# A change to a kernel

A Trainium2 kernel in raw Bass. Each change is traced through the code before it is run; then its result is given, and at the end why.

## The inputs

From the reference program:

~~~python
D_MODEL = 2048
BATCH = 1
SEQ = 256
DEPTH = 1
GRID_W = 64
D_MIX = D_MODEL
NH_A = 4
DH_A = D_MIX // 2 // NH_A
W_A = NH_A * DH_A
NH_B = 8
DH_B = (D_MIX - W_A) // NH_B
W_B = NH_B * DH_B
CHUNK = 64
WIN_ROWS_MAX = 8
WIN_COLS = 16
D_FF = ((8 * D_MODEL // 3 + 255) // 256) * 256
CONV_W = 3
N_MOD = 6
N_GATES = 4 * NH_A
IN_SIZES = (W_A, W_A, W_A, W_A, N_GATES, W_B, W_B, W_B)
IN_COLS = sum(IN_SIZES)
IN_SPLITS = tuple(int(s) for s in np.cumsum(IN_SIZES)[:-1])
EPS = 1e-6
DEPTH_2 = 2
N_MIXERS = 2
N_A = (DEPTH_2 + N_MIXERS - 1) // N_MIXERS
N_B = DEPTH_2 // N_MIXERS
NORM_EPS = 1e-6
SGU_BLOCK = 128
SGU_WIDTH = 2 * D_MODEL
SGU_GROUPS = 16
SGU_GROUP_DIM = SGU_WIDTH // SGU_GROUPS
MLA_HEADS = 16
Q_LORA_RANK = 448
KV_LORA_RANK = 512
QK_NOPE_DIM = 128
QK_ROPE_DIM = 64
V_HEAD_DIM = 128
MLA_WIDTH = MLA_HEADS * V_HEAD_DIM
ROPE_THETA = 10000.0
Q_BLOCK = 128
_drawn_inputs = setup_inputs
def setup_inputs(seed=0):
    out = dict(first_inputs(seed))
    for name, value in second_inputs(seed + 1).items():
        if name != "x":
            out[name + "_2"] = value
    return out
def setup_inputs(seed=0):
    import zlib
    import numpy as np
    out = dict(_drawn_inputs(seed))
    spreads = {}
    factors = {'g_norm1': 8.0,
     'g_head_a': 8.0,
     'rpb': 8.0,
     'g_norm2': 8.0,
     'conv_b': 8.0,
     'ada_b_2': 3.246,
     'post_g_2': 2.752,
     'sgu_norm_g_2': 6.012,
     'sgu_b_s_2': 5.077,
     'mla_q_norm_g_2': 8.0,
     'mla_kv_norm_g_2': 3.817}
    for name, (base, spread) in spreads.items():
        noise = np.random.default_rng([zlib.crc32(name.encode()), seed]).standard_normal(out[name].shape)
        drawn = base * np.exp(spread * noise) if base else spread * noise
        out[name] = __import__('jax').numpy.asarray(drawn.astype(out[name].dtype))
    for name, factor in factors.items():
        out[name] = (out[name] * factor).astype(out[name].dtype)
    return out
~~~

## The kernel

This version passes the check below. Parts that the changes do not touch are left out, as marked.

~~~python
from contextlib import ExitStack
import concourse.bass as bass
import numpy as np
from concourse import mybir
F32 = mybir.dt.float32
F32R = mybir.dt.float32r
ALU = mybir.AluOpType
ACT = mybir.ActivationFunctionType
AX = mybir.AxisListType
P = 128
D = 2048
KC = D // P
T = 256
TT = T // P
# ... lines 15 to 41 left out
COLUMNS = {"ka": (8, 1), "qa": (8, 1), "oa": (8, 1), "qb": (8, 1), "kb": (8, 1), "w_out": (16, 1),
           "w_up0": (2 * FH, 1), "w_down0": (16, 2), "w_up1": (2 * FH, 1), "w_down1": (16, 2), "sgu_e": (6, 1), "sgu_u": (SC - 6, 1),
           "sgu_z": (SC, 1), "lat": (8, 1), "mla_z": (16, 1)}
TOKENS = {"va": 2, "vb": 2, "sgu_v": 8, "sgu_out": 4, "mla_v": 4, "mla_out": 4}
PARTS = {"mla_v": 1, "sgu_out": 8}
HALVED = ["ka", "qa", "qb", "kb", "oa", "w_up0", "w_up1", "sgu_u", "sgu_z", "lat", "mla_z"]
W_IN = ["ka", "qa", "va", "qb", "kb", "vb", "oa"]
STAGES = W_IN + ["w_out", "w_up0", "w_down0", "w_up1", "w_down1", "sgu_e", "sgu_v", "sgu_u", "sgu_z", "sgu_out", "lat", "mla_z",
                 "mla_v", "heads", "mla_out"]
NPIECES, NUSES, PBASE, UBASE, HBASE, TBASE, _q, _u, _h, _t = {}, {}, {}, {}, {}, {}, 0, 0, 0, 0
for _name in STAGES:
    PBASE[_name], UBASE[_name], HBASE[_name], TBASE[_name] = _q, _u, _h, _t
    if _name in COLUMNS:
        NPIECES[_name], NUSES[_name] = COLUMNS[_name][0] * COLUMNS[_name][1], COLUMNS[_name][0]
    elif _name in TOKENS:
        NPIECES[_name], NUSES[_name] = PARTS.get(_name, 4) * TOKENS[_name], TT * TOKENS[_name]
        _t += TOKENS[_name]
    else:
        NPIECES[_name], NUSES[_name] = MH, 0
    _q += NPIECES[_name]
    _u += NUSES[_name]
    _h += NUSES[_name] if _name in HALVED else 0
TOTAL = _q
STAGE_OF = [(n, j) for n in STAGES for j in range(NPIECES[n])]
SH1, SC1, GA1, SH2, SC2, GA2, S0, C0, G0, S1, C1, G1 = range(12)
UNITS = 2
UCOLS = D // UNITS
APIECES = 16
APIECE = D // P // APIECES * UCOLS
QUARTERS = 4
QCOLS = D // QUARTERS
FIRST_PIECES = QUARTERS * KC
K_PE = [[3, 6, 9, 12], [3, 6, 9, 12], [3, 6, 9, 12], [3, 6, 9]]
FIRST_LOADS = [KC + 3, 2 * KC - 1, 2 * KC + 3]
# ... lines 76 to 82 stand in the diff
             ("sgu_u", 0, 26, 20), ("sgu_z", 0, 32, 28), ("sgu_out", 0, 28, 24), ("mla_z", 0, 16, 16)]
ADA_AT, _p = {}, FIRST_PIECES
for _s, _j, _slots, _n in ADA_SPANS:
    for _i in range(_n):
        _at = PBASE[_s] + _j + _i * _slots // _n
        ADA_AT.setdefault(_at, []).append(_p)
        _p += 1
assert _p == 12 * UNITS * APIECES
FOLDS = [(GA1, 1), (SH2, 2), (GA2, 1), (S0, 2), (G0, 1), (S1, 2), (G1, 1)]
FOLD_UNITS = 6
BLOCK = 32
LINE = 16
HSTEP = PIECE + 4 * LINE
CENTRED = {("w_down0", 1), ("w_down1", 1)}
PCOL, _n = {}, 0
for _name, _cols in [("c", KC), ("c2", KC), ("bias", 12 * KC), ("g1", KC), ("ghead", 8), ("g2", KC),
                     ("conv", FC * 4), ("gfinal", KC), ("pre", 2 * KC), ("post", 2 * KC), ("gsgu", SC),
                     ("gq", 4), ("gkv", 4), ("bi", 1)]:
    PCOL[_name] = _n
# ... lines 102 to 107 left out
SUMS = {n: i + 1 for i, n in enumerate(["norm1", "norm2", "final", "finalg", "pre1", "kv", "q"])}
ROUGH = ["norm2", "pre0", "pre1"]
EARLY = {"w_up0": 6, "sgu_e": 6, "lat": 8}
EARLY_OF = {"w_up0": "norm2", "sgu_e": "pre0", "lat": "pre1"}
RW = 2 * T + 4 * LINE
ROUGH_AT = {11: range(0, 3), 12: range(3, 6), 13: range(6, 9), 14: range(9, 12), 15: range(12, 15)}
PARTS_OF = {"norm2": [range(0, 3), range(3, 6), range(6, 9), range(9, 12), range(12, 16), range(0)],
            "pre0": [range(0, 3), range(3, 6), range(6, 9), range(9, 12), range(12, 16), range(0)],
            "pre1": [range(0), range(0, 3), range(3, 5), range(5, 8), range(8, 10), range(10, 13), range(13, 16), range(0)]}
GAP_SPLITS = {"pre1": ("lat", 2)}
H_NORMS = ["norm1", "norm2", "pre0", "pre1"]
A_STEPS = {("va", 7): ("scores", 0), ("qb", 1): ("mix", 0), ("qb", 3): ("norm", 0),
           ("qb", 4): ("scores", 1), ("qb", 6): ("mix", 1), ("kb", 0): ("norm", 1),
           ("kb", 1): ("scores", 2), ("kb", 3): ("mix", 2), ("kb", 5): ("norm", 2),
           ("kb", 6): ("scores", 3), ("vb", 0): ("mix", 3), ("vb", 2): ("norm", 3)}
A_SQUARES = {("qb", 2): 0, ("qb", 7): 1, ("kb", 4): 2, ("vb", 1): 3}
B_WAVES = {("vb", 3): 0, ("vb", 4): 1, ("vb", 5): 2, ("vb", 7): 3, ("oa", 0): 4, ("oa", 1): 5, ("oa", 2): 6, ("oa", 3): 7,
# ... lines 125 to 133 left out
def build(nc, a):
    with ExitStack() as ctx:
# ... lines 136 to 146 left out
        def raw_(q, n):
            return raw[:, q % SLOTS, 0:n]
        def lo_(q, n):
            return w_lo[:, q % SLOTS, 0:n]
        def hi_(q, n):
            return w_hi[:, high_slot(q):high_slot(q) + n]
# ... lines 153 to 195 left out
        ka = work("ka", [P, 8, T], 0)
        qa = work("qa", [P, 8, T], 2048)
        an = qa
        va = work("va", [P, TT, 1024], 4096)
        mask_a = work("mask_a", [P, 2, 512], 6144)
        qb = work("qb", [P, 8, T], 7168)
        ob = qb
        kb = work("kb", [P, 8, T], 9216)
        vb = work("vb", [P, TT, 1024], 11264)
# ... lines 205 to 240 left out
        y_tok = work("y_tok", [P, TT, D], 8192)
        sq_out = work("sq_out", [P, WCOLS], 2048)
        diag = work("diag", [P, TT, P], 2560)
# ... lines 244 to 258 left out
        rough = {"norm2": [work("rough_up", [P, KC, 2 * T + 2 * LINE], 7184, F32R)],
                 "pre0": [at_("rough_sgu0", [P, KC - 2, RW], o_h + 3 * LINE, F32R), work("rough_sgu1", [P, 2, RW], 13360, F32R)],
                 "pre1": [work("rough_lat", [P, KC, RW], 7216, F32R)]}
        early_bias = {"norm2": work("early_bias_up", [P, 8], 7184 + 2 * T + 8),
                      "pre0": at_("early_bias_sgu", [P, 8], o_h + 3 * LINE + 2 * T + 8),
                      "pre1": work("early_bias_lat", [P, 8], 7216 + 2 * T + 8)}
# ... lines 265 to 279 left out
        hi_ready = sem("hi_ready")
        lo_ready = sem("lo_ready")
        piece_done = sem("piece_done")
# ... lines 283 to 366 left out
        y_lo_ready = sem("y_lo_ready")
# ... lines 368 to 389 left out
        y_sq = sem("y_sq")
# ... lines 391 to 416 left out
        def whole(ap):
            return ap.bitcast(F32)
        def both(ap):
            return lambda c: (ap[:, c, :], ap[:, c, 0:T])
        def piece(stage, j):
            return PBASE[stage] + j
        def done(stage, c):
            return PBASE[stage] + (c + 1) * COLUMNS[stage][1]
# ... lines 425 to 428 left out
        def last_freed(stage):
            return [freed(stage, NUSES[stage] - 1 - r) for r in range(3)]
        def halved(stage, c):
            return HBASE[stage] + c + 1
        def elems(q):
            stage, j = STAGE_OF[q]
            return {"w_down0": 11 * P, "w_down1": 11 * P, "heads": 4 * HEADW}.get(stage, PIECE)
        def rough_part(norm, kc):
            first = KC - 2 if norm == "pre0" else KC
            return rough[norm][kc // first][:, kc % first, :]
# ... lines 439 to 446 left out
        def y_part(c):
# ... lines 448 to 462 left out
        def _(sp):
            sp.dma_start(par[:, :], a["par"]).then_inc(const_in, 16)
            sp.dma_start(flat(x[:, :, :]), a["x"]).then_inc(x_in, 16)
            def load_piece(q):
                stage, j = STAGE_OF[q]
                if q >= SLOTS:
                    sp.wait_ge(piece_done, q - SLOTS + 1)
                if stage in ("sgu_e", "sgu_u"):
                    src = a["sgu_u"][j + (EARLY["sgu_e"] if stage == "sgu_u" else 0)]
                else:
                    src = a["w_in"][q] if stage in W_IN else a[stage][j]
                sp.dma_start(raw_(q, elems(q)), src).then_inc(slot_full[q % SLOTS], 16)
            for p in range(FIRST_PIECES):
# ... lines 476 to 481 left out
                if p in FIRST_LOADS:
                    load_piece(FIRST_LOADS.index(p))
            for q in range(len(FIRST_LOADS), TOTAL):
                load_piece(q)
                if q == len(FIRST_LOADS):
# ... lines 487 to 493 left out
        def _(pe):
            def fold_group(n):
                v, count = FOLDS[n]
                if n == 0:
                    pe.wait_ge(sel_in, 16)
                    pe.wait_ge(unit_taken, 2 * QUARTERS)
                else:
                    pe.wait_ge(fold_taken, n)
                pe.wait_ge(*ada_used_by((v + count) * UNITS * APIECES - 1))
                s = v * UNITS % FOLD_UNITS
                src = fold[:, s:s + count * UNITS, :].rearrange("p u n -> p (u n)")
                pe.matmul(pv[:, 0:count * D // BLOCK], sel[:, :], src, start=True, stop=True).then_inc(fold_summed, 1)
            def columns(stage, c, src, need=None, late=None, order=None):
# ... lines 507 to 510 left out
                for part in range(parts):
                    q = piece(stage, c * parts + part)
                    count = elems(q) // P
                    if late is not None:
                        late()
                    pe.wait_ge(lo_ready, q + 1)
                    wh, wl = (halves(w(q, count * P), count) for w in (hi_, lo_))
                    for n_, k in enumerate(order or range(count)):
                        if need is not None and kc % 4 == 0:
                            need(kc // 4)
                        hl, hi = src(kc - n_ + k)
# ... lines 522 to 525 left out
                    mm.then_inc(piece_done, 1)
            def early_tile(stage, c, kc):
                n, q, r = UBASE[stage] + c, piece(stage, c), rough_part(EARLY_OF[stage], kc)
                dst = ring[n % 3]
                if kc == 0:
                    if n >= 3:
                        pe.wait_ge(bank_free[n % 3], n // 3)
                    pe.wait_ge(lo_ready, q + 1)
                wh, wl = (halves(w(q, PIECE), KC) for w in (hi_, lo_))
# ... lines 535 to 537 left out
                if kc == KC - 1:
                    mm.then_inc(piece_done, 1)
            def rough_needed(stage, kc):
                pe.wait_ge(rough_ready, rough_count(EARLY_OF[stage], kc))
            def column_pair(stage, src, need):
# ... lines 543 to 545 left out
                pe.wait_ge(lo_ready, q + 2)
                for kc in range(KC):
                    need(kc)
                    hl, hi = src(kc)
                    for c in range(2):
                        dst = ring[(n + c) % 3]
                        wh, wl = (halves(w(q + c, PIECE), KC) for w in (hi_, lo_))
                        pe.matmul(dst[:, :], wh[:, kc, :], hl, start=(kc == 0), stop=False, skip_group_check=True)
                        mm = pe.matmul(dst[:, 0:T], wl[:, kc, :], hi, start=False, stop=(kc == KC - 1), skip_group_check=True)
                        if kc == KC - 1:
                            mm.then_inc(piece_done, 1)
            def tokens(stage, blk, need=None, after=None, src=lambda kc: h[:, kc, :]):
                n, parts = UBASE[stage] + TT * blk, PARTS.get(stage, 4)
                for part in range(parts):
                    q = piece(stage, parts * blk + part)
                    pe.wait_ge(lo_ready, q + 1)
                    wh, wl = (halves(w(q, PIECE), 4) for w in (hi_, lo_))
                    for tt in range(TT):
                        dst = ring[(n + tt) % 3]
                        if part == 0 and n + tt >= 3:
                            pe.wait_ge(bank_free[(n + tt) % 3], (n + tt) // 3)
                        for k in range(4):
                            kc = 4 * part + k
                            if need is not None and tt == 0:
                                need(kc)
                            h_hi, h_lo = src(kc)[:, tt * P:(tt + 1) * P], src(kc)[:, T + tt * P:T + (tt + 1) * P]
                            pe.matmul(dst[:, :], h_hi, wh[:, k, :], start=(kc == 0), stop=False, skip_group_check=True)
                            pe.matmul(dst[:, :], h_hi, wl[:, k, :], start=False, stop=False, skip_group_check=True)
                            mm = pe.matmul(dst[:, :], h_lo, wh[:, k, :], start=False, stop=(kc == 4 * parts - 1), skip_group_check=True)
                        if part == parts - 1 and tt == 0:
                            mm.then_inc(tokens_0, 1)
                    mm.then_inc(piece_done, 1)
                    if after is not None:
                        after(parts * blk + part)
# ... lines 580 to 606 left out
            def sum_squares(halves_):
                first = True
# ... lines 609 to 611 left out
                for name, half in halves_:
                    pe.wait_ge(*((sqg_added, PAIRS - 1) if half else (sq_added, ADDED[name])))
                    for j in range(2):
                        pe.matmul(pn[:, half * T:(half + 1) * T], ones[:, :], (ssqg if half else ssq)[:, j, :], start=first, stop=False,
                                  skip_group_check=True)
                        first = False
# ... lines 618 to 648 left out
            def column_part(c, q):
                pe.wait_ge(lo_ready, c + 1)
                wh, wl = halves(hi_(c, PIECE), KC), halves(lo_(c, PIECE), KC)
# ... lines 652 to 656 left out
                if q == QUARTERS - 1:
                    mm.then_inc(piece_done, 1)
# ... lines 659 to 689 left out
            def a_head_scores(hd_):
# ... lines 691 to 696 left out
                for sc in range(TT):
                    for dc in range(2):
                        pe.matmul(px[0][:, sc * T:(sc + 1) * T], ka[:, 2 * hd_ + dc, sc * P:(sc + 1) * P],
# ... lines 700 to 705 left out
            def a_head_mix(hd_):
                pe.wait_ge(a_probs, 2 * hd_ + 2)
                if hd_ == 0:
                    for free, n in last_freed("va"):
# ... lines 710 to 712 left out
                for tc in range(TT):
                    for d in range(2):
                        seen = range(tc + 1) if d == 0 else range(tc, TT)
                        for sc in seen:
                            first, last = sc == seen[0], sc == seen[-1]
                            probs = decay[:, d, sc * T + tc * P:sc * T + (tc + 1) * P]
                            pe.matmul(px[3][:, 2 * tc + d:2 * tc + d + 1], probs, ones[:, 0:1], start=first, stop=last)
                            mm = pe.matmul(px[1 + d][:, tc * DH_A:(tc + 1) * DH_A], probs, va[:, sc, hd_ * DH_A:(hd_ + 1) * DH_A],
                                           start=first, stop=last)
# ... lines 722 to 729 left out
            def b_wave(w):
# ... lines 731 to 738 left out
                if 0 <= w - 2:
                    hd_ = w - 2
                    pe.wait_ge(b_ptsb, hd_ + 1)
                    if hd_ == 0 or hd_ == 4:
                        for tt in range(TT):
                            free, n = freed("vb", TT * (hd_ // 4) + tt)
                            pe.wait_ge(free, n)
                    for sc in range(TT):
                        mm = pe.matmul(px[hd_ % 4][:, 0:T], vb[:, sc, hd_ * DH_B:(hd_ + 1) * DH_B], pt_b[hd_ % 2][:, sc, :],
                                       start=(sc == 0), stop=(sc == 1))
                    mm.then_inc(b_num, 1)
                if w < NH_B:
# ... lines 751 to 756 left out
                    for tt in range(TT):
                        mm = pe.matmul(px[w % 4][:, tt * T:(tt + 1) * T], qb[:, w, tt * P:(tt + 1) * P], kb[:, w, :],
# ... lines 759 to 762 left out
            def w_in_after(part, j):
                if (part, j) == ("ka", 7):
# ... lines 765 to 774 left out
                if (part, j) in B_WAVES:
                    if B_WAVES[part, j] == 0:
                        fold_group(0)
                    b_wave(B_WAVES[part, j])
            for part in W_IN:
                if part in TOKENS:
                    for blk in range(TOKENS[part]):
                        tokens(part, blk, after=lambda j: w_in_after(part, j))
                else:
                    for c in range(8):
                        if part != "ka" or c >= len(FIRST_LOADS):
                            columns(part, c, both(h))
                        w_in_after(part, c)
            for c in range(KC):
                columns("w_out", c, mixed, (lambda g: pe.wait_ge(mix_ready, 2 * (g + 1))) if c == 0 else None,
                        order=[*range(8, KC), *range(8)] if c == 0 else None)
                if c == 9:
                    fold_group(1)
            for half in range(2):
                up, down = f"w_up{half}", f"w_down{half}"
                if half == 0:
# ... lines 796 to 804 left out
                    fold_group(2)
                else:
                    stage_columns(up)
                for c in range(COLUMNS[down][0]):
                    if half == 1 and c == 10:
                        fold_group(3)
# ... lines 811 to 819 left out
            for blk in range(TOKENS["sgu_v"]):
                tokens("sgu_v", blk, h_needed("pre0") if blk == 0 else None, src=lambda kc: h_sgu[:, kc, :])
# ... lines 822 to 825 left out
                    pe.wait_ge(mix_zeroed, 1)
                if r == 0:
                    pe.wait_ge(mixw_full[s], (g // 8 + 1) * 32)
                if g >= 4:
                    pe.wait_ge(vm_taken, g - 3)
                for c in range(2):
                    for n in range(TT):
                        mm = pe.matmul(px[g % 4][:, c * T + n * P:c * T + (n + 1) * P],
                                       v_sgu[:, n, g * 2 * P + c * P:g * 2 * P + (c + 1) * P],
                                       mixw[s][:, r, 0:P], start=True, stop=True)
                mm.then_inc(vm_ready, 1)
            for c in range(EARLY["sgu_e"], SC):
                columns("sgu_u", c - EARLY["sgu_e"], both(h_sgu))
                if c == SC - GROUPS:
                    fold_group(4)
                if c >= SC - GROUPS:
                    mix_group(c - (SC - GROUPS))
# ... lines 843 to 850 stand in the diff
            def pair_sum(p):
                buf = pre_bufs[p % 4]
                if p < PAIRS - 1:
                    pe.wait_ge(pre_added, p + 1)
                    pe.matmul(pn[:, 0:T], ones[:, :], buf[:, 0, :], start=(p == 0), stop=False).then_inc(pre_summed, 1)
                else:
                    pe.wait_ge(pre_sq, PAIRS)
                    for j in range(2):
                        mm = pe.matmul(pn[:, 0:T], ones[:, :], buf[:, j, :], start=False, stop=(j == 1))
                    mm.then_inc(ss_ready, 1)
            def post0_turn(kc, tt):
                if kc == 12:
                    pe.wait_ge(*freed("sgu_out", NUSES["sgu_out"] - 2 + tt))
                return scaled_turn(px[1 + kc // 2 % 3], y0_tok, diag0, kc, tt)
            for n in range(4, 6):
                pe.wait_ge(*freed("sgu_out", n))
            pe.wait_ge(ms_ready, SUMS["finalg"])
# ... lines 868 to 906 left out
            for c in range(MH):
                columns("mla_z", c, both(h), (lambda g: h_needed("pre1")(4 * g + 3)) if c == 0 else None, late={2: latent_squares, 9: rotated_key, 14: doubled_key}.get(c))
            pe.wait_ge(lat_lo_ready, 2)
            for g in range(TOKENS["mla_v"]):
                n, q = UBASE["mla_v"] + TT * g, piece("mla_v", g)
                pe.wait_ge(lo_ready, q + 1)
                wh, wl = (halves(w(q, PIECE), 4) for w in (hi_, lo_))
# ... lines 914 to 923 left out
                mm.then_inc(piece_done, 1)
# ... lines 925 to 927 left out
            def project(hn, kcs):
                A, B, q = bank_a[hn % HBANKS], px[hn % HBANKS], piece("heads", hn)
                wh, wl = (halves(w(q, 4 * HEADW), 4) for w in (hi_, lo_))
                for kc in kcs:
                    if kc == 0:
# ... lines 933 to 937 left out
                        pe.wait_ge(lo_ready, q + 1)
# ... lines 939 to 944 left out
                    if kc == 3:
                        mm.then_inc(piece_done, 1)
# ... lines 947 to 974 left out
                    scores(s - 1)
                project(s, (1, 2))
                if s >= 2:
                    transposes(s - 2)
                project(s, (3,))
            values(MH - 3)
            scores(MH - 1)
            for j in range(2):
                pe.wait_ge(head_free[j], MH // HBANKS)
            def last_heads(kc):
                if kc == 2:
                    transposes(MH - 2)
                if kc == 4:
                    values(MH - 2)
                if kc == 5:
                    transposes(MH - 1)
                if kc == 8:
# ... lines 992 to 999 stand in the diff
                return scaled_turn(px[kc // 2 % 4], y_tok, diag, kc, tt)
            for n in range(4, 6):
                pe.wait_ge(*freed("mla_out", n))
            pe.wait_ge(diag_ready, 3)
            for kc in range(8):
                post1_turn(kc, 0)
            pe.wait_ge(diag_ready, 4)
            for p in range(PAIRS):
                if p >= 4:
                    pe.wait_ge(out_ready, p - 3)
                for kc in (2 * p, 2 * p + 1):
                    if p >= 4:
                        post1_turn(kc, 0)
                    mm = post1_turn(kc, 1)
                mm.then_inc(y_turned, 1)
        @block.scalar
        def _(act):
            chain = Chain(act, act_step)
            def split(q):
                if q >= HSLOTS:
                    act.wait_ge(piece_done, q - HSLOTS + 1)
                n = elems(q)
                act.wait_ge(slot_full[q % SLOTS], (q // SLOTS + 1) * 16)
                act.activation(hi_(q, n), raw_(q, n), ACT.Copy).then_inc(hi_ready, 1)
# ... lines 1024 to 1033 left out
            def first_half(stage, c, dst, src=None):
                act.wait_ge(piece_done, done(stage, c))
# ... lines 1036 to 1038 left out
            def squares(name, p, src):
                if p:
                    act.wait_ge(sq_added, p + ADDED[name] - (PAIRS - 1))
                act.activation(flat(sqt[:, :, :]), src, ACT.Square).then_inc(sq_ready, 1)
# ... lines 1043 to 1140 left out
            def mix_high(dst, src, c):
                act.activation(dst, src[:, c:c + 2, :], ACT.Copy).then_inc(mix_hi, 1)
            w_in_dst = {"ka": ka, "qa": qa, "va": va, "oa": oa, "qb": qb, "kb": kb, "vb": vb}
            for part, j in W_IN_PIECES:
                dst = w_in_dst[part]
                if (part, j) == ("ka", 0):
                    split(3)
                begin(part, j, part != "ka" or j >= 2)
                if (part, j) == ("ka", 2):
                    gate_logs()
                if (part, j) == ("ka", 4):
# ... lines 1152 to 1157 left out
                if (part, j) == ("vb", 0):
# ... lines 1159 to 1164 left out
                if part in TOKENS:
                    if j % 4 == 3:
                        blk = j // 4
                        for tt in range(TT):
                            if tt == 0:
                                act.wait_ge(tokens_0, TBASE[part] + blk + 1)
                            else:
                                act.wait_ge(piece_done, piece(part, j + 1))
# ... lines 1173 to 1195 left out
            def pair_squares(stage, norm, p, src):
                summed(stage, 2 * p + 1)
                squares(norm, p, src)
            for c in range(KC):
                begin("w_out", c)
                if c and c % 2 == 0:
                    pair_squares("w_out", "norm2", c // 2 - 1, x_pair(c // 2 - 1))
                if c in ROUGH_AT:
                    if c == min(ROUGH_AT):
                        rough_shift("norm2", 1, SH2)
                    summed("w_out", ROUGH_AT[c][-1])
                    for kc in ROUGH_AT[c]:
                        rough_high("norm2", kc)
            summed("w_out", KC - 2)
            last_square("norm2", 0)
            summed("w_out", KC - 1)
# ... lines 1212 to 1258 left out
            for half in range(2):
# ... lines 1260 to 1278 left out
                for j in range(NPIECES[down]):
# ... lines 1280 to 1306 left out
            for blk in range(TOKENS["sgu_v"]):
# ... lines 1308 to 1310 left out
                for tt in range(TT):
                    if tt == 0:
                        act.wait_ge(tokens_0, TBASE["sgu_v"] + blk + 1)
                    else:
                        act.wait_ge(piece_done, piece("sgu_v", 4 * blk + 4))
# ... lines 1316 to 1356 left out
            def y_high(c):
                act.wait_ge(y_ready, c + 1)
                act.activation(y_part(c)[:, 0:T], ztmp[:, c % 4, :], ACT.Copy).then_inc(y_hi_ready, 1)
            for c in range(SC):
# ... lines 1361 to 1365 left out
                if c >= 4:
                    act.wait_ge(y_lo_ready, c - 3)
                first_half("sgu_z", c, ztmp[:, c % 4, :])
            def row_squares(stage, junk, blk, first):
                parts = PARTS.get(stage, 4)
                for tt in range(TT):
                    if tt == 0:
                        act.wait_ge(tokens_0, TBASE[stage] + blk + 1)
                    else:
                        act.wait_ge(piece_done, piece(stage, parts * (blk + 1)))
                    n = first + TT * blk + tt
                    if n > first:
                        act.wait_ge(y_sq, n)
                    act.activation(junk[:, :], bank(stage, TT * blk + tt)[:, :], ACT.Square,
                                   accum_out=stat[tt][:, blk:blk + 1]).then_inc(y_sq, 1)
                    if blk == TOKENS[stage] - 1:
                        act.wait_ge(y_ms, first // 4 + tt + 1)
                        act.activation(stat[tt][:, 6:7], stat[tt][:, 5:6], ACT.Sqrt).then_inc(y_std, 1)
            for j in range(NPIECES["sgu_out"]):
                begin("sgu_out", j)
# ... lines 1386 to 1390 left out
                if j % 8 == 7:
                    row_squares("sgu_out", sq_out0, j // 8, 0)
            split(piece(*GAP_SPLITS["pre1"]))
            for p in range(PAIRS):
                act.wait_ge(x_ready, p + 1)
                if p == 0:
                    rough_shift("pre1", 5, S1)
                for kc in (2 * p, 2 * p + 1):
                    rough_high("pre1", kc)
# ... lines 1400 to 1402 left out
            root("pre1")
            for c in range(8):
                begin(*("lat", c + 1) if c < 7 else ("mla_z", 0))
                early_shift("lat", c, lat[:, c, :])
                modulate("pre1", S1, PARTS_OF["pre1"][c])
# ... lines 1408 to 1433 left out
            for g in range(TOKENS["mla_v"]):
                begin("mla_v", g)
                for tt in range(TT):
                    if tt == 0:
                        act.wait_ge(tokens_0, TBASE["mla_v"] + g + 1)
                    else:
                        act.wait_ge(piece_done, piece("mla_v", g + 1))
                    act.activation(v_lat[g][:, tt, :], bank("mla_v", TT * g + tt)[:, :], ACT.Copy).then_inc(freed("mla_v", TT * g + tt)[0], 1)
            def projected(hn):
                j = hn % HBANKS
                act.wait_ge(piece_done, piece("heads", hn + 1))
# ... lines 1445 to 1461 left out
            for s in range(MH + 3):
                if 1 <= s <= MH:
                    projected(s - 1)
                if s < MH:
                    begin("heads", s)
                if s >= 3:
                    head_high(s - 3)
                if 1 <= s <= MH:
                    exponents(s - 1)
                if 2 <= s < MH + 2:
                    turned(s - 2)
                if s >= MH:
                    begin("mla_out", s - MH)
            act.activation(stat[0][:, 11:12], ones[:, 0:1], ACT.Sqrt)
            for blk in range(TOKENS["mla_out"]):
                for j in range(3 if blk == 0 else 0, 4):
                    begin("mla_out", 4 * blk + j)
# ... lines 1479 to 1484 stand in the diff
                pool.tensor_tensor(buf[:, 0, :], buf[:, 0, :], buf[:, 1, :], ALU.add).then_inc(pre_added, 1)
        @block.vector
        def _(dve):
            chain = Chain(dve, dve_step)
            tt_ = dve.tensor_tensor
            ts_ = dve.tensor_scalar
            stt = dve.scalar_tensor_tensor
            def split(q):
                dve.wait_ge(hi_ready, q + 1)
                n = elems(q)
                tt_(lo_(q, n), raw_(q, n), whole(hi_(q, n)),
                    ALU.subtract).then_inc(lo_ready, 1)
            def add_ada(p):
                u, k = divmod(p, APIECES)
                cond, dst = 0 if u < 6 * UNITS else 1, acc[:, :]
                dve.wait_ge(ada_full[p % ASLOTS], p // ASLOTS * 16 + 16 - FIRST_PIECES // 8 * 16)
                w, c = ada[:, p % ASLOTS, :], csil[:, cond, k:k + 1]
# ... lines 1502 to 1512 left out
            def take_group(n):
                v, count = FOLDS[n]
                cols = slice(v * KC, (v + count) * KC)
                bias = slice(PCOL["bias"] + cols.start, PCOL["bias"] + cols.stop)
                dve.wait_ge(fold_summed, n + 1)
                sums = pv[:, 0:count * D // BLOCK].rearrange("p (c j) -> p c j", j=P // BLOCK)
                for j in range(P // BLOCK):
                    rows = slice(BLOCK * j, BLOCK * (j + 1))
                    ins = tt_(mods[rows, cols], sums[rows, :, j], par[rows, bias], ALU.add)
                ins.then_inc(fold_taken, 1)
                dve.wait_ge(fold_taken, n + 1)
# ... lines 1524 to 1559 left out
            def first_low(q):
                for kc in range(4 * q, 4 * q + 4):
                    dve.wait_ge(hh_ready, kc + 1)
                    stt(h[:, kc, T:2 * T], nt[:, kc % 4, :], mod(SH1, kc), whole(h[:, kc, 0:T]), ALU.add, ALU.subtract).then_inc(h_ready, 1)
# ... lines 1564 to 1570 left out
            def rsqrt_mean(name, width, half=0, dst=rstd, src=pn):
                dve.wait_ge(ss_ready, SUMS[{"final": "finalg", "kv": "q"}.get(name, name)])
                ts_(rstd[:, :], src[:, half * T:(half + 1) * T], 1.0 / width, EPS, ALU.mult, ALU.add).then_inc(ms_ready, 1)
                dve.wait_ge(std_ready, SUMS[name])
                chain.link(dve.reciprocal(dst[:, :], rstd[:, :]))
            def modulation(norm, g, gc, scale):
                ins = stt(gain[:, H_NORMS.index(norm), :], mods[:, scale * KC:(scale + 1) * KC], 1.0, pcols(g, KC, gc), ALU.add, ALU.mult)
                if norm == "pre0":
                    chain.link(ins)
                    k = H_NORMS.index(norm)
                    ins = tt_(gain[:, k, :], gain[:, k, :], pcols("gfinal", KC), ALU.mult)
                if norm in ROUGH:
                    ins.then_inc(gain_set, 1)
                    dve.wait_ge(gain_set, ROUGH.index(norm) + 1)
                else:
                    chain.link(ins)
            def rough_shift(norm, shift):
                dve.wait_ge(rough_hi, rough_count(norm, -1))
                for r, at, n in rough_shifts(norm):
                    ins = tt_(r[:, :, 2 * T + 1], mods[:, shift * KC + at:shift * KC + at + n], whole(r[:, :, 2 * T]), ALU.subtract)
                ins.then_inc(rough_ready, 1)
            def rough_low(norm, kc):
                k, r = H_NORMS.index(norm), rough_part(norm, kc)
                dve.wait_ge(rough_hi, rough_count(norm, kc))
                stt(r[:, 0:T], x[:, kc, :], gain[:, k, kc:kc + 1], whole(r[:, T:2 * T]), ALU.mult, ALU.subtract).then_inc(rough_ready, 1)
            def early_scale(stage, c, dst):
                dve.wait_ge(piece_done, done(stage, c))
# ... lines 1598 to 1605 left out
            def part_shifted(norm, c, shift):
                k = H_NORMS.index(norm)
                for kc in PARTS_OF[norm][c]:
                    dve.wait_ge(hh_ready, k * KC + kc + 1)
                    stt(h_of(norm)[:, kc, T:2 * T], nt[:, kc % 4, :], mod(shift, kc), whole(h_of(norm)[:, kc, 0:T]), ALU.add, ALU.subtract).then_inc(h_ready, 1)
            def normed(norm, shift):
# ... lines 1612 to 1616 left out
                for kc in range(KC):
                    dve.wait_ge(hh_ready, k * KC + kc + 1)
                    stt(h[:, kc, T:2 * T], nt[:, kc % 4, :], mod(shift, kc), whole(h[:, kc, 0:T]), ALU.add, ALU.subtract).then_inc(h_ready, 1)
# ... lines 1620 to 1623 left out
            def residual(stage, c, gate):
                dve.wait_ge(piece_done, done(stage, c))
                xc, src = x[:, c, :], bank(stage, c)
                chain.link(stt(xc, src[:, 0:T], mod(gate, c), xc, ALU.mult, ALU.add))
                stt(xc, src[:, T:2 * T], mod(gate, c), xc, ALU.mult, ALU.add).then_inc(freed(stage, c)[0], 1)
            dve.memset(ones[:, :], 1.0).then_inc(ones_set, 1)
            dve.memset(gates[0:GROW, :, :], 0.0)
            dve.wait_ge(silu_c, 1)
            for q in range(QUARTERS):
                for k in K_DVE[q]:
                    first_piece(q, k)
                    if (q, k) == (0, 10):
                        rsqrt_mean("norm1", D)
                    if (q, k) == (0, 14):
                        dve.wait_ge(gw_hi_ready, 1)
                        tt_(gw_lo[:, :], gw[:, :], whole(gw_hi[:, :]), ALU.subtract).then_inc(gw_lo_ready, 1)
                    if q and k == 4:
                        first_xn(q - 1)
                        take(q - 1, 0)
                    if q and k == 7:
                        first_low(q - 1)
                    if (q, k) in FIRST_SPLITS:
                        split(FIRST_SPLITS.index((q, k)))
# ... lines 1647 to 1652 stand in the diff
                    dve.wait_ge(gate_ps, 1)
                    chain.link(ts_(gates[G, 0, :], px[0][G, 0:T], pcol("bi", 0, G), None, ALU.add))
                    chain.link(ts_(gates[G, 1, :], px[0][64:GWIDE, 0:T], pcol("bi", 0, slice(64, GWIDE)), None, ALU.add))
                    stt(gates[G, 2, :], gates[G, 1, :], -1.0, gates[G, 1, :], ALU.mult, ALU.min).then_inc(gate_rows, 1)
                elif n == 1:
                    dve.wait_ge(gate_exp, 1)
                    chain.link(stt(gates[G, 1, :], gates[G, 1, :], 0.0, gates[G, 3, :], ALU.min, ALU.subtract))
                    for rows, step in ((slice(0, NH_A), 1), (slice(32, GROW), -1)):
                        chain.link(dve.tensor_tensor_scan(gates[rows, 4, ::step], ones[rows, 0:1].to_broadcast([NH_A, T]),
                                                          gates[rows, 1, ::step], 0.0, ALU.mult, ALU.add))
                    chain.link(tt_(gates[G, 5, :], gates[G, 0, :], gates[G, 4, :], ALU.subtract))
                elif n == 2:
                    for rows, step in ((slice(0, NH_A), 1), (slice(32, GROW), -1)):
                        chain.link(dve.tensor_tensor_scan(gates[rows, 6, ::step], gates[rows, 5, ::step], gates[rows, 5, ::step],
                                                          -3.0e38, ALU.max, ALU.max))
                    chain.link(ts_(neg_rows[G, 0:T], gates[G, 6, :], -1.0, None, ALU.mult))
                    stt(gates[G, 7, :], gates[G, 4, :], -1.0, gates[G, 6, :], ALU.mult, ALU.subtract).then_inc(rows_ready, 1)
# ... lines 1670 to 1737 left out
            def mix_low(dst, src, c, n):
                dve.wait_ge(mix_hi, n)
                tt_(dst[:, :, T:2 * T], src[:, c:c + 2, :], whole(dst[:, :, 0:T]), ALU.subtract).then_inc(mix_ready, 1)
            w_in_dst = {"ka": ka, "qa": qa, "oa": oa, "qb": qb, "kb": kb}
            for part, j in W_IN_PIECES:
# ... lines 1743 to 1745 left out
                if (part, j) == ("ka", 0):
# ... lines 1747 to 1750 left out
                begin(part, j, urgent, part != "ka" or j >= 2)
# ... lines 1752 to 1761 left out
                if part == "ka" and 1 <= j < 4:
# ... lines 1763 to 1778 left out
            take_group(0)
            for c in range(KC):
                begin("w_out", c)
                if c and c % 2 == 0:
                    add_squares("norm2", c // 2 - 1)
                residual("w_out", c, GA1)
                if c in ROUGH_AT:
                    if c == min(ROUGH_AT):
                        take_group(1)
                        modulation("norm2", "g2", 0, SC2)
# ... lines 1789 to 1803 left out
            def glu_low(k):
                dve.wait_ge(glu_hi_ready, k + 1)
                tt_(glu[:, k % FH, T:2 * T], conv[:, k % 2, :], whole(glu[:, k % FH, 0:T]), ALU.subtract).then_inc(glu_lo_ready, 1)
# ... lines 1807 to 1833 left out
            for half in range(2):
# ... lines 1835 to 1853 left out
                for j in range(NPIECES[down]):
# ... lines 1855 to 1859 left out
                    if half == 0 and j == 0:
                        take_group(2)
                    if j % 2:
                        residual(down, j // 2, GA2)
                    if half == 1 and j % 2 and j // 2 in ROUGH_AT:
                        if j // 2 == min(ROUGH_AT):
                            take_group(3)
                            modulation("pre0", "pre", 0, C0)
# ... lines 1868 to 1887 left out
            for j in range(NPIECES["sgu_v"]):
# ... lines 1889 to 1912 left out
            for c in range(EARLY["sgu_e"], SC):
# ... lines 1914 to 1927 left out
                    for tt in range(TT):
                        ts_(v_sgu[:, tt, part], v_sgu[:, tt, part], stat[tt][:, 29:30], None, ALU.mult).then_inc(v_normed, 1)
                if c == SC - GROUPS + 2:
                    take_group(4)
                if c >= SC - GROUPS:
                    mixed_group(c - (SC - GROUPS))
            def y_product(c):
                dve.wait_ge(z_silu, c + 1)
                tt_(ztmp[:, c % 4, :], ztmp[:, c % 4, :], gu[:, c, :], ALU.mult).then_inc(y_ready, 1)
            def y_low(c):
                dve.wait_ge(y_hi_ready, c + 1)
                tt_(y_part(c)[:, T:2 * T], ztmp[:, c % 4, :], whole(y_part(c)[:, 0:T]), ALU.subtract).then_inc(y_lo_ready, 1)
            for c in range(SC):
                begin("sgu_z", c)
                if c >= 1:
                    y_product(c - 1)
                if c >= 2:
# ... lines 1945 to 1956 stand in the diff
                    if tt == 0:
                        copy_out(stage, y_, n, first)
# ... lines 1959 to 1965 stand in the diff
                for kc in (2 * p, 2 * p + 1):
                    ins = stt(x[:, kc, :], bank_[:, kc % 2 * T:(kc % 2 + 1) * T], gain[:, 4, kc:kc + 1], x[:, kc, :], ALU.mult, ALU.add)
                return ins
            for j in range(NPIECES["sgu_out"]):
                begin("sgu_out", j)
                if j == 0:
                    y_product(SC - 1)
                    y_low(SC - 2)
                    y_low(SC - 1)
# ... lines 1975 to 1983 stand in the diff
                post_pair(p, px[1 + p % 3]).then_inc(x_ready, 1)
                if p == 0:
                    rough_shift("pre1", S1)
                else:
                    for kc in (2 * p - 2, 2 * p - 1):
                        rough_low("pre1", kc)
            for kc in (KC - 2, KC - 1):
                rough_low("pre1", kc)
            split(piece(*GAP_SPLITS["pre1"]))
            rsqrt_mean("pre1", D)
            for c in range(8):
                early_scale("lat", c, lat[:, c, :])
                part_scaled("pre1", c)
                begin(*("lat", c + 1) if c < 7 else ("mla_z", 0))
                part_shifted("pre1", c, S1)
            for c in range(MH):
                if c:
                    begin("mla_z", c)
# ... lines 2002 to 2012 left out
                if c == 3:
                    rsqrt_mean("kv", KVR, 0, src=px[2])
# ... lines 2015 to 2018 left out
                if c == 5:
                    rsqrt_mean("q", QR, 1, src=px[2])
# ... lines 2021 to 2025 left out
                if c == 7:
                    for part in range(2):
                        k = slice(4 * part, 4 * part + 4)
                        dve.wait_ge(lat_hi_ready, part + 1)
                        tt_(lat_hl[:, k, T:2 * T], lat[:, k, :], whole(lat_hl[:, k, 0:T]), ALU.subtract).then_inc(lat_lo_ready, 1)
# ... lines 2031 to 2045 left out
            def head_low(hn):
                dve.wait_ge(m_hi, hn + 1)
                tt_(h[:, hn, T:2 * T], zo[:, hn, :], whole(h[:, hn, 0:T]), ALU.subtract).then_inc(o_ready, 1)
# ... lines 2049 to 2063 left out
            for s in range(MH + 3):
                if 1 <= s <= MH:
                    rope_products(s - 1)
                if s >= 3:
                    head_out(s - 3)
                if 1 <= s <= MH:
                    maxima(s - 1)
                if s < MH:
                    begin("heads", s)
                if 1 <= s <= MH:
                    probabilities(s - 1)
                if s >= 3:
                    head_low(s - 3)
                if s >= MH:
                    begin("mla_out", s - MH)
            blocks_out = TOKENS["mla_out"]
            for blk in range(blocks_out):
                for j in range(3 if blk == 0 else 0, 4):
                    begin("mla_out", 4 * blk + j)
# ... lines 2083 to 2091 stand in the diff
def constants():
    f = np.float32
    t = np.arange(T)
    mask_a = np.zeros((P, 2, TT, T), f)
    for sc in range(TT):
        s = (np.arange(P) + sc * P)[:, None]
        mask_a[:, 0, sc] = np.where(t[None] >= s, 0.0, NEG)
        mask_a[:, 1, sc] = np.where(t[None] <= s, 0.0, NEG)
    c = np.arange(GRID_W)
    lo = np.clip(c - WIN_COLS // 2, 0, GRID_W - WIN_COLS)[:, None]
    win = np.where((c[None] >= lo) & (c[None] < lo + WIN_COLS), 0.0, NEG).astype(f)
    cst = np.zeros((P, 1024), f)
    half = ROPE // 2
    inv = (f(10000.0) ** (-np.arange(0, ROPE, 2, dtype=f) / f(ROPE))).astype(f)
    ang = (t.astype(f)[:, None] * inv[None, :]).astype(f)
    cos, sin = np.cos(ang).T, np.sin(ang).T
    cst[:, 0:256] = np.concatenate([cos, cos, -sin, sin])
    q = np.arange(P)[:, None]
# ... lines 2110 to 2129 left out
def lay_out(i):
# ... lines 2131 to 2147 left out
    put("pre", columns_of(i["pre_g_2"].reshape(-1)))
# ... lines 2149 to 2169 left out
    d["w_out"] = blocks(i["w_out"][0])
# ... lines 2171 to 2185 left out
    first = ada[:, 0:2 * D].reshape(KC, P, 2, QUARTERS, QCOLS).transpose(3, 0, 1, 2, 4).reshape(-1, P, APIECE)
    ada = ada.reshape(APIECES, KC // APIECES, P, 12 * UNITS, UCOLS).transpose(3, 0, 2, 1, 4)
    d["ada"] = np.concatenate([first, np.ascontiguousarray(ada).reshape(-1, P, APIECE)[FIRST_PIECES:]])
# ... lines 2189 to 2194 left out
    d["sgu_out"] = wide_blocks(i["sgu_w_out_2"][0])
# ... lines 2196 to 2208 left out
    d["mla_out"] = wide_blocks(i["mla_w_out_2"][0])
# ... lines 2210 to 2220 left out
~~~

## The check

Each version is built for the chip and then run in the instruction-level simulator with its race detector on. The run must end, and the outputs must be finite and agree with the reference within bounds. A version can fail by a data race, a semaphore race, a deadlock, NaN or inf, wrong values, a read of memory that it has not written, or a refusal by the build. The simulator fills memory that was never written with NaN and refuses most reads of bytes that still belong to an earlier tile.

## Change 1, to the kernel above

~~~diff
--- before.py
+++ after.py
@@ -76,7 +76,7 @@
 K_DVE = [[k for k in range(KC) if k not in K_PE[q]] for q in range(QUARTERS)]
 N_PE = [sum(len(K_PE[i]) for i in range(q)) for q in range(QUARTERS + 1)]
 N_DVE = [sum(len(K_DVE[i]) for i in range(q)) for q in range(QUARTERS + 1)]
-FIRST_SPLITS = [(1, 11), (2, 1), (2, 10)]
+FIRST_SPLITS = [(1, 11), (2, 1)]
 FIRST_USED = N_DVE[QUARTERS]
 ADA_SPANS = [("ka", 4, 12, 18), ("va", 0, 8, 14), ("qb", 0, 16, 28), ("vb", 0, 15, 24), ("w_out", 0, 9, 12),
              ("w_up0", 6, 37, 32), ("w_down0", 0, 32, 18), ("w_up1", 0, 44, 42), ("w_down1", 0, 12, 4), ("sgu_v", 0, 32, 40),
@@ -843,8 +843,8 @@
             for c in range(SC):
                 columns("sgu_z", c, both(h_sgu))
             for blk in range(TOKENS["sgu_out"]):
-                tokens("sgu_out", blk, (lambda kc: pe.wait_ge(y_lo_ready, kc + 1)) if blk == 0 else None, src=y_part)
-            fold_group(5)
+                tokens("sgu_out", blk, (lambda kc: pe.wait_ge(y_lo_ready, kc + 1)) if blk == 0 else None,
+                       lambda j: fold_group(5) if j == NPIECES["sgu_out"] - 2 else None, src=y_part)
             def scaled_turn(bank_, y_, dg, kc, tt):
                 lo = kc % 2 * T + tt * P
                 return pe.matmul(bank_[:, lo:lo + P], y_[:, tt, kc * P:(kc + 1) * P], dg[:, tt, :], start=True, stop=True)
@@ -992,8 +992,8 @@
                     values(MH - 1)
                 pe.wait_ge(o_ready, kc + 1)
             for blk in range(TOKENS["mla_out"]):
-                tokens("mla_out", blk, last_heads if blk == 0 else None)
-            fold_group(6)
+                tokens("mla_out", blk, last_heads if blk == 0 else None,
+                       lambda j: fold_group(6) if j == NPIECES["mla_out"] - 3 else None)
             def post1_turn(kc, tt):
                 if kc == 12:
                     pe.wait_ge(*freed("mla_out", NUSES["mla_out"] - 2 + tt))
@@ -1479,6 +1479,11 @@
                 row_squares("mla_out", sq_out, blk, 8)
         @block.gpsimd
         def _(pool):
+            q = len(FIRST_LOADS) - 1
+            pool.wait_ge(lo_ready, q)
+            pool.wait_ge(hi_ready, q + 1)
+            n = elems(q)
+            pool.tensor_tensor(lo_(q, n), raw_(q, n), whole(hi_(q, n)), ALU.subtract).then_inc(lo_ready, 1)
             for p in range(PAIRS - 1):
                 pool.wait_ge(pre_sq, p + 1)
                 buf = pre_bufs[p % 4]
@@ -1647,6 +1652,7 @@
             first_xn(QUARTERS - 1)
             take(QUARTERS - 1, 0)
             first_low(QUARTERS - 1)
+            dve.wait_ge(lo_ready, len(FIRST_LOADS))
             G = slice(0, GROW)
             def gate_step(n):
                 if n == 0:
@@ -1945,12 +1951,17 @@
                     y_low(c - 2)
                 second_half("sgu_z", c, ztmp[:, c % 4, :])
             def copy_out(stage, y_, n, first):
-                dve.wait_ge(y_sq, first + n + 1)
+                if n < NUSES[stage] - 1:
+                    dve.wait_ge(y_sq, first + n + 1)
+                else:
+                    dve.wait_ge(piece_done, PBASE[stage] + NPIECES[stage])
                 blk, tt = divmod(n, TT)
                 dve.tensor_copy(y_[:, tt, blk * WCOLS:(blk + 1) * WCOLS], bank(stage, n)[:, :]).then_inc(freed(stage, n)[0], 1)
             def row_roots(stage, y_, dg, first):
                 for tt in range(TT):
                     n = NUSES[stage] - TT + tt
+                    if tt == TT - 1:
+                        copy_out(stage, y_, n, first)
                     dve.wait_ge(y_sq, first + n + 1)
                     chain.link(dve.tensor_reduce(stat[tt][:, 4:5], stat[tt][:, 0:4], AX.X, ALU.add))
                     ts_(stat[tt][:, 5:6], stat[tt][:, 4:5], 1.0 / D, EPS, ALU.mult, ALU.add).then_inc(y_ms, 1)
@@ -1959,7 +1970,6 @@
                     dve.wait_ge(y_std, first // 4 + tt + 1)
                     chain.link(dve.reciprocal(stat[tt][:, 7:8], stat[tt][:, 6:7]))
                     ts_(dg[:, tt, :], ident[:, :], stat[tt][:, 7:8], None, ALU.mult).then_inc(diag_ready, 1)
-                copy_out(stage, y_, NUSES[stage] - 1, first)
             def post_gain(layer, gate):
                 chain.link(tt_(gain[:, 4, :], pcols("post", KC, layer * KC), mods[:, gate * KC:(gate + 1) * KC], ALU.mult))
             def post_pair(p, bank_):
@@ -1975,9 +1985,9 @@
                 if j % 8 == 7 and j < 31:
                     for tt in range(TT):
                         copy_out("sgu_out", y0_tok, TT * (j // 8) + tt, 0)
+            take_group(5)
             post_gain(0, G0)
             row_roots("sgu_out", y0_tok, diag0, 0)
-            take_group(5)
             modulation("pre1", "pre", KC, C1)
             for p in range(PAIRS):
                 dve.wait_ge(y_turned, p + 1)
@@ -2083,9 +2093,9 @@
                 if blk < blocks_out - 1:
                     for tt in range(TT):
                         copy_out("mla_out", y_tok, TT * blk + tt, 8)
-            row_roots("mla_out", y_tok, diag, 8)
             take_group(6)
             post_gain(1, G1)
+            row_roots("mla_out", y_tok, diag, 8)
             for p in range(PAIRS):
                 dve.wait_ge(y_turned, PAIRS + p + 1)
                 post_pair(p, px[p % 4]).then_inc(out_ready, 1)
~~~

### Trace

1. Diff, in order.
 - `FIRST_SPLITS` loses `(2, 10)`: DVE no longer splits weight piece 2.
 - `fold_group(5)` moves from after all `sgu_out` pieces into the `after` hook at `j == NPIECES["sgu_out"] - 2`. It touches `pv`, `fold`, `fold_summed`.
 - `fold_group(6)` moves likewise to `NPIECES["mla_out"] - 3`.
 - gpsimd gains one subtract: `raw_`, `hi_` and `lo_` of piece 2, `lo_ready` +1.
 - DVE gains `dve.wait_ge(lo_ready, 3)`.
 - `copy_out` of the last use waits on `piece_done` instead of `y_sq`. `row_roots` issues it at the start of `tt == 1`.
 - `take_group(5)` and `take_group(6)` move ahead of `post_gain` and `row_roots`.

2. Split of piece 2. DVE splits piece 0 at (1,11) and piece 1 at (2,1), giving `lo_ready` 1 and 2. Pool runs with q = 2: it waits `lo_ready` >= 2 and `hi_ready` >= 3, then brings `lo_ready` to 3.
 Can DVE's next split also meet the value 3? The new `dve.wait_ge(lo_ready, len(FIRST_LOADS))` follows `first_low(QUARTERS - 1)`, and the printed W_IN loop starts after it. Values 1 and 2 come only from DVE, because Pool waits for 2. Each value therefore has one possible incrementer.

3. Data of piece 2. `raw_` was filled by the load behind `slot_full`, which ACT waited on before `hi_ready`. `hi_` is ACT's output, covered by `hi_ready` >= 3. PE's `column_part` waits `lo_ready` >= c + 1, so c = 2 waits for Pool. Refills of the raw and high slots wait on `piece_done`, which follows those matmuls. All operands are SBUF, legal for GpSimd, and the fp32 view `whole(...)` is the one DVE used. The allocation of `w_lo` is left out, so an alias with first-phase scratch cannot be settled from the print.

4. Could the new DVE wait close a cycle? Pool needs DVE's second split, already issued, and ACT's third high part, which DVE itself needed at (2,10) before. Nothing printed makes that high part depend on DVE's gate steps. No cycle shows.

5. Fold 5. NPIECES is 8 * 4 = 32, so the hook fires at j = 30. The first trips j = 0, 1 and middle trip j = 15 return None.
 It needs ada piece (9 + 2) * 32 - 1 = 351. Running the spans: 64, 82, 96, 124, 148, 160, 192, 210, 252, 256, 296, 316, 344, 368, 384. Piece 351 is number 7 of the `sgu_out` span, placed at slot 7 * 28 // 24 = 8, well before 30.
 Fold slots: 9 * 2 % 6 = 0, four units 0:4. The remaining units 22 and 23 use slots 4 and 5, so no overwrite. `fold_taken` >= 5 comes from `take_group(4)` during `sgu_u`.

6. Fold 6. NPIECES is 16, so the hook fires at j = 13, in block 3. It needs ada piece 383, placed in `mla_z` at 15. `fold_taken` >= 6 comes from `take_group(5)`.
 Does `pv` meet a bank still used by the heads? Its declaration is left out. By j = 13 PE has waited `o_ready` through 16 in block 0, and every `values` and `transposes` call was issued by then, so head outputs have been consumed.
 Does its `start=True` clear a ring group's bits? By the Trainium skill's PSUM page the clear covers the written bank only, and folds 1 and 4 already run beside live ring results, so `pv` is evidently separate from the ring.

7. Does DVE's earlier `take_group(5)` deadlock? It waits `fold_summed` 6, signalled after PE piece 30. DVE has by then passed `begin("sgu_out", 31)` and the copies of uses 0 to 5. PE piece 31 needs nothing from `take_group`. For layer 1, `take_group(6)` waits on j = 13 after all `begin` calls. ACT can stay blocked on `y_ms` only until DVE enters `row_roots`. No cycle. `post_gain` reads G0 from group 4 and G1 after `take_group(6)`'s own `fold_taken` wait.

8. The last copy, stage `sgu_out`, n = 7. Before, `dve.wait_ge(y_sq, first + n + 1)` put it behind ACT's Square of the same bank. Now it has `dve.wait_ge(piece_done, PBASE[stage] + NPIECES[stage])`. ACT's tt = 1 turn waits the same count, `piece(stage, parts * (blk + 1))`, and `y_sq` >= 7, then reads `bank(stage, 7)[:, :]`. DVE's `tensor_copy` reads `bank(stage, 7)[:, :]` too. Both cover all partitions and 512 columns.

9. Is there another order between the two reads? ACT issues Square(6), waits `y_ms`, issues Sqrt with `y_std`, then Square(7). DVE issues reduce, `y_ms`, copy(6), waits `y_std` 1, reciprocal, the diagonal multiply, then copy(7). `y_std` 1 releases DVE after Square(6), not Square(7). The `y_sq` >= 8 wait stands after copy(7) in the new `row_roots`. ACT waits on nothing that copy(7) raises. The reads are unordered, and both become ready shortly after `y_std`: a 512-element Square lasts several hundred nanoseconds while DVE has only two short operations first.
 Do two reads matter? The Trainium skill's PSUM page says ScalarE and VectorE on one bank and quadrant at once raise PSUM_COLLISION, read against read included, and mostly return wrong data.

10. Remaining effect: `freed` for use 7 no longer implies that Square(7) is finished. The bank's next writer is `lat` column 2. It also waits `lo_ready` for `lat` piece 2, whose high half ACT splits after `row_squares`. That reuse stays ordered. `mla_out` repeats step 8 at its use 7, with counts from 8, and has no later ring writer.

11. Weighing. The splits, folds and takes close on their counts. The unordered same-bank reads of step 8 do not: they occur first at the end of `sgu_out` and again at `mla_out`. The doubt is whether the detector treats two reads of one bank as a conflict; if it does not, values remain correct in simulation. The forecast is a PSUM bank conflict between ACT's Square and DVE's last `copy_out`.

Verdict before the run: it fails with a data race (chance of passing: 41 in 100).

### Result

The version failed with a data race.

~~~text
PsumBankConflict: PSUM bank conflict (core 0): DVE READ(pm1) and the earlier Activation READ(pm1) both use PSUM bank 1, partitions 0-31, and nothing orders them: the earlier instruction is Activation instruction #1359 and engine DVE is only synchronized with Activation instructions through #1358.
Prior Instruction I-18173 : ACT Activation wait:S[y_sq]>=7 out=[dt.float32@sq_out0_120_set:[[512, 128], [1, 512]], dt.float32@stat1_58_set+3:[[32, 128], [1, 1]]] in=[dt.float32@pm1_set:[[512, 128], [1, 512]], 0, 1, 0] func=ActivationFunctionType.Square  update:S[y_sq]++1
Current Instruction I-22571 : DVE TensorCopy wait:S[piece_done]>=352 out=[dt.float32@y0_tok_119_set+3584:[[4096, 128], [1, 512]]] in=[dt.float32@pm1_set:[[512, 128], [1, 512]]]  update:S[bank_free1]++1
~~~

## Trying a fix

Steps 8 and 9 found this fault. Activation #1359 is the Square of `sgu_out` use 7 in `pm1`, waiting `y_sq` >= 7. DVE's TensorCopy waits only `piece_done` >= 352, so it is ordered through #1358. The `else` branch in `copy_out` must give way to `y_sq`, which also mends `mla_out`.

~~~diff
--- before.py
+++ after.py
@@ -1952,8 +1952,5 @@
                 second_half("sgu_z", c, ztmp[:, c % 4, :])
             def copy_out(stage, y_, n, first):
-                if n < NUSES[stage] - 1:
-                    dve.wait_ge(y_sq, first + n + 1)
-                else:
-                    dve.wait_ge(piece_done, PBASE[stage] + NPIECES[stage])
+                dve.wait_ge(y_sq, first + n + 1)
                 blk, tt = divmod(n, TT)
                 dve.tensor_copy(y_[:, tt, blk * WCOLS:(blk + 1) * WCOLS], bank(stage, n)[:, :]).then_inc(freed(stage, n)[0], 1)
~~~

The last copies wait for `y_sq` 8 and 16, raised by the Squares that read the same banks, so neither pair overlaps. ACT issues each last Square after the first root and before it waits for the second `y_ms`, so the copy at the start of `tt == 1` closes no cycle. The early copy, folds, takes and Pool split stay. The remaining risk is the earlier fold 6, which the first fault may have hidden, since the declaration of `pv` is left out. Chance of passing: 88 in 100.

The patched version passed the check.

The run confirms that the restored `y_sq` wait cures the fault in both stages; the patched version was not run on a chip. It gives up the overlap of each last copy with the Square of its bank. The early place, folds, takes and Pool split stay, and no run tested them alone. The order through #1358 does not come from `piece_done`, as the try suggests: DVE's earlier wait for `y_std` 1 puts it behind ACT's first Sqrt, which ACT issues before that Square. "must give way" is too strong: moving `row_roots`' own `y_sq` wait above the copy would order the pair too.

## Why change 1 failed

The rule comes from the message and from the Trainium skill's PSUM page: two engines on one bank and quadrant must be ordered, reads included. PE's count orders each reader behind the matmuls, not the readers among themselves. Before the change, DVE's wait for the Square's own increment protected the last copy.

A run on a chip would be harmed if the two reads overlap: the page reports PSUM_COLLISION for ScalarE-read with VectorE-read and mostly wrong data. Not run there.

The trace in hindsight. Steps 8 and 9 decided it, and the message confirms the pair and the missing order. The ada total of 384, piece 351 at slot 8, the count of 352, and `lat` column 2 as next writer all recount.

Step 6 rested on a guess ("evidently separate") about `pv`; steps 3 and 4 had left-out allocations or lines behind them. The failing run settles the doubt of step 11: the detector does count two reads of one bank. Use 7 of `mla_out` was not reached by that message; the shared `copy_out` mends it as well. The patched version keeps the Pool subtract, the moved folds and the moved takes, and passes with them, so the check found no conflict in them together.

To carry over. When a wait on another reader of a PSUM bank is replaced by a wait on the producer, check what still orders the two readers: ScalarE and VectorE reads of one bank and quadrant conflict even though neither writes.
